# A change to a kernel

A Trainium2 kernel in Tile. Each change is traced through the code before it is run; then its result is given, and at the end why.

## The inputs

From the reference program:

~~~python
D_MODEL = 2048
BATCH = 1
SEQ = 256
DEPTH = 1
MEM_LEN = 256
N_BRANCH = 4
MIX_WIDTH = D_MODEL // 4
NSA_HEAD_DIM = 64
NSA_HEADS = MIX_WIDTH // NSA_HEAD_DIM
NSA_KV_GROUPS = 2
NSA_GQA = NSA_HEADS // NSA_KV_GROUPS
NSA_N_BRANCH = 3
NSA_CMP_LEN = 32
NSA_CMP_STRIDE = 16
NSA_SEL_BLOCK = 64
NSA_N_SEL = 16
NSA_WINDOW = 512
NSA_Q_BLOCK = 128
NSA_FORCE_SCORE = 1e6
HGRN_HEAD_DIM = 128
HGRN_HEADS = MIX_WIDTH // HGRN_HEAD_DIM
HGRN_CHUNK = 64
HGRN_F_MIN = 1e-6
POOL_WINDOWS = (2, 4, 8, 16)
POOL_GROUPS = 4
POOL_GROUP_DIM = MIX_WIDTH // POOL_GROUPS
SG_CHUNK = 128
SG_HEADS = 4
SG_HEAD_DIM = MIX_WIDTH // SG_HEADS
X_HEADS = 4
X_HEAD_DIM = 128
X_WIDTH = X_HEADS * X_HEAD_DIM
D_FF = 5632
CONV_WIDTH = 3
LN_EPS = 1e-5
NEG_INF = -1e30
DEEPNORM_ALPHA = (2 * DEPTH) ** 0.25
DEEPNORM_BETA = (8 * DEPTH) ** -0.25
W_IN_COLS = sum(IN_SPLITS)
N_MEM = 256
MLSTM_WIDTH = D_MODEL // 2
MLSTM_HEADS = 4
MLSTM_HEAD_DIM = MLSTM_WIDTH // MLSTM_HEADS
MLSTM_CHUNK = 64
def setup_inputs(seed=0):
    out = dict(first_inputs(seed))
    for name, value in second_inputs(seed + 1).items():
        if name != "x":
            out[name + "_2"] = value
    return out
def setup_inputs(seed=0):
    import zlib
    import numpy as np
    out = dict(_drawn_inputs(seed))
    spreads = {}
    factors = {'nsa_cmp_pos': 2.89,
     'hgrn_norm_g': 6.471,
     'pool_scale': 4.862,
     'sg_ln_g': 8.0,
     'sg_ln_b': 8.0,
     'sg_b': 5.568,
     'mem_ln_g': 8.0,
     'mem_ln_b': 7.231,
     'ffn_conv_b': 8.0,
     'conv_b_2': 8.0,
     'mh_g_2': 8.0,
     'rel_bias_2': 3.138}
    for name, (base, spread) in spreads.items():
        noise = np.random.default_rng([zlib.crc32(name.encode()), seed]).standard_normal(out[name].shape)
        drawn = base * np.exp(spread * noise) if base else spread * noise
        out[name] = jnp.asarray(drawn.astype(out[name].dtype))
    for name, factor in factors.items():
        out[name] = (out[name] * factor).astype(out[name].dtype)
    return out
~~~

## The kernel

This version passes the check below. Parts that the changes do not touch are left out, as marked.

~~~python
import math
from contextlib import ExitStack, contextmanager
import numpy as np
import concourse.bass as bass
import concourse.tile as tile
from concourse import mybir
F32 = mybir.dt.float32
F32R = mybir.dt.float32r
I32 = mybir.dt.int32
AF = mybir.ActivationFunctionType
ALU = mybir.AluOpType
AX = mybir.AxisListType
PSUM = bass.MemoryType.PSUM
P = 128
S = 256
D = 2048
KD = D // P
DFF = 5632
ALPHA = 2.0 ** 0.25
# ... lines 20 to 26 stand in the diff
CO = {}
def host_constants():
    p = np.arange(128)[:, None]
    parts = []
    off = 0
    def add(name, a):
        nonlocal off
        full = np.zeros((128, a.shape[1]), np.float32)
        full[: a.shape[0]] = a
        CO[name] = (off, a.shape[1])
        off += a.shape[1]
        parts.append(full)
    add("ident", np.eye(128, dtype=np.float32))
    dist = 128 + p - np.arange(256)[None, :]
    add("anti", np.eye(128, dtype=np.float32)[::-1])
    add("dist", np.where(dist >= 0, -dist, NEG).astype(np.float32))
    slopes = 2.0 ** -(np.arange(1, 9))
    ends = np.arange(15) * 16 + 31
    cb = np.zeros((128, 2, 8, 15))
    fl = np.zeros((128, 2))
    for t in range(2):
        dc = (t * 128 + p) - ends[None, :]
        for h in range(8):
            cb[:, t, h] = np.where(dc >= 0, -slopes[h] * dc, NEG)
        fl[:, t] = (dc >= 0).any(1)
    cb = cb.reshape(128, 2, 4, 2, 15).transpose(0, 3, 1, 2, 4)
    add("cmpb", cb.reshape(128, -1).astype(np.float32))
    add("flag", np.repeat(fl, 4, 1).astype(np.float32))
    add("scan", np.tile((np.arange(256) % 64 != 0).astype(np.float32)[None], (128, 1)))
# ... lines 56 to 59 left out
    add("triu", (p <= q).astype(np.float32))
# ... lines 61 to 88 left out
        return self.h[k // 4][:, k % 4], self.l[k // 4][:, k % 4]
class Kern:
    def __init__(self, ctx, tc, a, out, dbg=None):
        self.ctx, self.tc, self.nc, self.a, self.out = ctx, tc, tc.nc, a, out
        self.dbg = dbg or {}
        self.pool = ctx.enter_context(tc.tile_pool(name="main", bufs=1))
        self.ps = ctx.enter_context(tc.tile_pool(name="psum", bufs=1, space=PSUM))
        self.dram = ctx.enter_context(tc.tile_pool(name="dram", bufs=1, space=bass.MemoryType.DRAM))
# ... lines 97 to 102 stand in the diff
        self.bg.append(gen)
        self.born[id(gen)] = len(self.late)
        return gen
    def put_off(self, f):
        self.late.append([f, 0])
    def flush(self, age=0):
        while self.late and self.late[0][1] >= age:
            f, _ = self.late.pop(0)
            for g in self.born:
                self.born[g] = max(0, self.born[g] - 1)
            f()
    def step(self, gen):
        try:
            next(gen)
        except StopIteration:
            self.bg.remove(gen)
    def tick(self):
        for x in self.late:
            x[1] += 1
        self.flush(2)
        ok = [g for g in self.bg[:2] if self.born[id(g)] == 0]
# ... lines 124 to 126 left out
    def finish(self, *gens):
        self.flush()
        for g in gens:
            while g in self.bg:
                self.step(g)
    def dump(self, name, ap, sl=None):
        if name in self.dbg:
            d = self.dbg[name]
            self.nc.gpsimd.dma_start(d if sl is None else d[sl], ap)
    def b4(self, shape=None, dt=F32, name="b4"):
        return self.pool.tile(shape or [P, 2, 512], dt, name=name, tag="b4", bufs=NB4)
    def sm(self, shape, name, bufs=2, dt=F32):
        return self.cur.tile(shape, dt, name=name, tag=name, bufs=bufs)
    def com(self, shape, name, bufs=2, dt=F32):
        return self.pool.tile(shape, dt, name=name, tag=name, bufs=bufs)
# ... lines 142 to 151 left out
    def f32(self, ap):
        return ap.bitcast(F32)
    def split(self, src, h, l, scale=None):
        nc = self.nc
        if scale is None:
            nc.scalar.copy(h, src)
            nc.vector.tensor_tensor(l, src, self.f32(h), op=ALU.subtract)
        else:
            nc.scalar.mul(h, src, scale)
            nc.vector.scalar_tensor_tensor(l, src, scale, self.f32(h), op0=ALU.mult, op1=ALU.subtract)
    def new_split(self, ng, name):
        return Split([self.b4([P, 4, S], F32R, name + "h") for _ in range(ng)],
                     [self.b4([P, 4, S], F32R, name + "l") for _ in range(ng)])
    def wload(self, w, c0, ncol, kg, nk=4):
        with self.tc.high_priority():
            return self._wload(w, c0, ncol, kg, nk)
    def _wload(self, w, c0, ncol, kg, nk):
        nc = self.nc
# ... lines 170 to 176 stand in the diff
            wl = self.pool.tile([P, 2, W], F32R, name="wl", tag="wl", bufs=NHL)
            nc.scalar.copy(wh[:, :, :ncol], raw[:, h:h + 2, :ncol])
            nc.vector.tensor_tensor(wl[:, :, :ncol], raw[:, h:h + 2, :ncol], self.f32(wh)[:, :, :ncol], op=ALU.subtract)
# ... lines 180 to 192 stand in the diff
        for t in range(2):
            ts = slice(t * P, (t + 1) * P)
            for i, (k, wh, wl) in enumerate(ws):
# ... lines 196 to 205 stand in the diff
                    cb(t, accs[t])
    def gemm_T(self, x, w, nk, c0, segs, cb, rows=None):
        nc = self.nc
        ncol = max(o + n for o, n in segs)
        o0 = min(o for o, n in segs)
        wide = max(ncol, rows[0] + rows[1]) if rows else ncol
        accs = [self.psg(name=f"acc{t}")[:, :ncol - o0] for t in range(2)]
        ra = self.pst([P, S], "rowacc") if rows else None
        ev = self.b4(name="ev")
        for ws, first, last in self.weights(w, nk, c0, wide):
            self.tok_products(accs, x, ws, slice(o0, ncol), first, last)
            if rows:
                rs = slice(rows[0], rows[0] + rows[1])
                d = ra[:rows[1]]
                for i, (k, wh, wl) in enumerate(ws):
# ... lines 221 to 227 stand in the diff
                nc.scalar.copy(ev[:, t, :ncol - o0], accs[t])
            if rows:
                rows[2](ra[:rows[1]])
            def late():
                for b in range(0, len(segs), 2):
                    p = self.pst([P, 2, S], "pT")
                    for t in range(2):
                        for i, (o, n) in enumerate(segs[b:b + 2]):
                            self.tr(p[:n, i, t * P:(t + 1) * P], ev[:, t, o - o0:o - o0 + n])
                    cb(b // 2, p)
            self.put_off(late)
    def tr(self, out, in_):
        n = in_.shape[0]
        self.nc.tensor.transpose(out, in_, self.ident[:n, :n])
    def to_split(self, tok, h, l, scale=None):
        p = self.pst([P, 2, S], "ptr")
        for k in range(2):
            for t in range(2):
                self.tr(p[:, k, t * P:(t + 1) * P], tok(t)[:, k * P:(k + 1) * P])
# ... lines 247 to 262 stand in the diff
            return ap.rearrange("(k p) -> k p", p=P)
        ln = [("mem", a["mem_ln_g"], a["mem_ln_b"]), ("mix", a["ln_mix_g"][0], a["ln_mix_b"][0]),
              ("x", a["ln_x_g"][0], a["ln_x_b"][0]), ("ffn", a["ln_ffn_g"][0], a["ln_ffn_b"][0]),
              ("n0", a["ln_g_2"][0, 0], a["ln_b_2"][0, 0]), ("n1", a["ln_g_2"][0, 1], a["ln_b_2"][0, 1])]
        self.lnrow = {n: (g, b) for n, g, b in ln}
        self.lnrow["n2"] = (a["ln_g_2"][0, 2], a["ln_b_2"][0, 2])
        groups = [[("hlb", a["hgrn_lb_logits"].rearrange("l (h p) -> (l h) p", p=P), 4),
                   ("pscale", rows(a["pool_scale"][0]), 4)]]
        for i in range(2):
            g = []
            for n, gg, bb in ln[3 * i:3 * i + 3]:
                g += [("g_" + n, rows(gg), KD), ("b_" + n, rows(bb), KD)]
            groups.append(g)
        nf = DFF // P
        groups.append([(f"fcw{j}", rows(a["ffn_conv_w"][0, j]), nf) for j in range(2)])
        groups.append([("fcw2", rows(a["ffn_conv_w"][0, 2]), nf), ("fcb", rows(a["ffn_conv_b"][0]), nf)])
        groups.append([(f"mcw{j}", rows(a["conv_w_2"][0, j]), 16) for j in range(4)] + [("mcb", rows(a["conv_b_2"][0]), 16)])
        self.vec = {}
        for g in groups:
            r = self.com([P, P], "cvrow", 2)
# ... lines 283 to 291 left out
            nc.vector.tensor_copy(t, p[:, :o])
            o = 0
            for n, ap, k in g:
                self.vec[n] = t[:, o:o + k]
                o += k
    def rstd(self, out, var):
        nc = self.nc
# ... lines 299 to 316 stand in the diff
        for c in range(4):
            for k2 in range(2):
                p = self.pst([P, 2, S], "lnp")
                y = self.com([P, 2, S], "tmp2")
                for k in range(2):
                    for t in range(2):
                        self.tr(p[:, k, t * P:(t + 1) * P], r[c][:, t, (k2 * 2 + k) * P:(k2 * 2 + k + 1) * P])
                for k in range(2):
                    kk = c * 4 + k2 * 2 + k
                    if k == 0:
                        nc.scalar.activation(y[:, k], p[:, k], AF.Identity, scale=gc[:, kk:kk + 1], bias=bc[:, kk:kk + 1])
# ... lines 328 to 330 left out
                self.split(y, x.h[c][:, k2 * 2:k2 * 2 + 2], x.l[c][:, k2 * 2:k2 * 2 + 2])
                yield
    def ln_tok(self, r, which):
        nc = self.nc
        for c in range(4):
            gb = self.load_gb(which, c)
            yield
            yield
            for t in range(2):
                nc.vector.tensor_tensor(r[c][:, t], r[c][:, t], gb[:, 0], op=ALU.mult)
                nc.vector.tensor_tensor(r[c][:, t], r[c][:, t], gb[:, 1], op=ALU.add)
            yield
    def load_gb(self, which, c):
        nc = self.nc
        g, b = self.lnrow[which]
        gb = self.b4([P, 2, 512], name="gb")
        cs = slice(c * 512, (c + 1) * 512)
        nc.gpsimd.dma_start(gb[:, 0], g[cs].partition_broadcast(P))
        nc.gpsimd.dma_start(gb[:, 1], b[cs].partition_broadcast(P))
# ... lines 350 to 373 stand in the diff
            x = self.b4(name=name)
            (eng or self.nc.sync).dma_start(x, src[:, c * 512:(c + 1) * 512].rearrange("(t p) c -> p t c", p=P))
            res.append(x)
        return res
    def transpose_all(self, tok, x):
        for c in range(4):
            for k2 in range(2):
                self.to_split(lambda t: tok[c][:, t, k2 * 256:(k2 + 1) * 256],
                              x.h[c][:, k2 * 2:k2 * 2 + 2], x.l[c][:, k2 * 2:k2 * 2 + 2])
            yield
    def nsa(self, x0, w_in, br):
        nc, a, cst = self.nc, self.a, self.cst
# ... lines 386 to 388 left out
        self.gemm_T(x0, w_in, KD, 0, SEGS, cb_q)
# ... lines 390 to 405 left out
        self.gemm_T(x0, w_in, KD, 512, SEGS, cb1)
        def cb2(b, ps):
# ... lines 408 to 410 left out
            else:
                nc.scalar.activation(th, ps[:24, 0], AF.Tanh, scale=0.5)
        self.gemm_T(x0, w_in, KD, 1024, [(0, P), (P, P), (256, 24)], cb2)
        return q, kvc, kd, vT, th
    def nsa_attn(self, st, br):
        nc, a, cst = self.nc, self.a, self.cst
        q, kvc, kd, vT, th = st
# ... lines 418 to 446 left out
        for kv in range(2):
            for g in range(2):
                src = cx[:, kv, g].rearrange("p (b i two) -> p b i two", two=2, i=8)[:, :, :, 0]
                for ab in range(2):
                    nc.vector.tensor_tensor(xab[:, ab, kv, g], src,
# ... lines 452 to 477 left out
        for par in range(2):
# ... lines 479 to 484 left out
            nc.vector.tensor_tensor(s1, sc, cst["cmpb"][:, par * 120:(par + 1) * 120].rearrange("p (h c) -> p h c", h=8), op=ALU.add)
            mx = self.sm([P, 8], "ncm")
            nc.vector.tensor_reduce(mx, s1, axis=AX.X, op=ALU.max)
            nc.vector.tensor_tensor(s1, s1, mx.unsqueeze(2).to_broadcast([P, 8, 15]), op=ALU.subtract)
# ... lines 489 to 491 left out
            nc.vector.tensor_tensor(mx, mx, cst["flag"], op=ALU.mult)
            mv = mx.rearrange("p (t j) -> p t j", t=2)
            nc.vector.tensor_tensor(mv, mv, gate[:, :, :, 0].rearrange("p t (j o) -> p t j o", o=2)[:, :, :, par], op=ALU.mult)
            nc.vector.tensor_tensor(s1, s1, mx.unsqueeze(2).to_broadcast([P, 8, 15]), op=ALU.mult)
            pc.append(s1)
        yield
        def scores(h):
# ... lines 499 to 502 left out
            for t in range(2):
                nk = (t + 1) * P
                sc = self.pst([P, 2, nk])
                for b in range(2):
                    nc.tensor.matmul(sc[:, b], q[hs, j, t * P:(t + 1) * P], kd[hs, b, g, 0:nk], start=True, stop=True)
                s = self.sm([P, 2, nk], f"ns{t}", 2)
                dm = cst["dist"][:, 256 - nk:256].unsqueeze(1).to_broadcast([P, 2, nk])
# ... lines 510 to 513 left out
                for b in range(2):
                    nc.scalar.activation(s[:, b], s[:, b], AF.Exp, bias=mx[:, b:b + 1], accum_out=sm[:, b:b + 1])
# ... lines 516 to 519 left out
                pr.append(s)
            return pr
        def transposes(h, pr):
            hb, j = h % 2, h // 2
            pT = []
            for b in range(2):
# ... lines 526 to 531 left out
                pT.append(pt)
# ... lines 533 to 581 left out
    def hgrn(self, st, br):
        nc, a, cst = self.nc, self.a, self.cst
# ... lines 584 to 609 left out
            nc.vector.tensor_tensor_scan(b[:, h], cst["scan"], lf[:, h], 0.0, op0=ALU.mult, op1=ALU.add)
# ... lines 611 to 616 left out
        def level(li, zl, zr):
            for t in range(2):
                ps = self.pst([P, 4, P])
                ts = slice(t * P, (t + 1) * P)
# ... lines 621 to 624 left out
        for li, m in enumerate((1, 2, 4, 8, 16, 32, 64)):
# ... lines 626 to 629 left out
            nb = 4 * S // (2 * m)
# ... lines 631 to 644 left out
        for c in range(2):
            cs = slice(c * 64, c * 64 + 64)
# ... lines 647 to 666 left out
        for t in range(2):
# ... lines 668 to 674 left out
            sq = self.com([P, 512], "tmp2", 2)
# ... lines 676 to 679 left out
        nc.gpsimd.tensor_tensor(ms, ms, self.nhalf.rearrange("p (t h) -> p t h", t=2), op=ALU.pow)
# ... lines 681 to 687 left out
        for k2 in range(2):
            self.to_split(lambda t: o[:, t, k2 * 256:(k2 + 1) * 256], br.h[1][:, k2 * 2:k2 * 2 + 2],
                          br.l[1][:, k2 * 2:k2 * 2 + 2], 0.5)
    def pool_mix(self, x0, w_in, br):
        nc, a, cst = self.nc, self.a, self.cst
        c = self.b4([P, 4, S], name="pc")
        def cb(b, ps):
            nc.vector.tensor_copy(c[:, 2 * b:2 * b + 2], ps)
        self.gemm_T(x0, w_in, KD, 3352, SEGS, cb)
        return c
    def pool_out(self, c, br):
        nc, a, cst = self.nc, self.a, self.cst
# ... lines 700 to 705 left out
        for gi in range(4):
# ... lines 707 to 711 left out
            nc.vector.tensor_tensor(fix, nxt[:, gi, 0:16], cst["pool"][:, gi * 16:(gi + 1) * 16], op=ALU.mult)
            mean = self.sm([P, S], "pmean", 2)
            nc.vector.scalar_tensor_tensor(mean, nxt[:, gi], 1.0 / (2 * w), c[:, gi], op0=ALU.mult, op1=ALU.subtract)
            nc.vector.tensor_tensor(mean[:, 0:16], fix, c[:, gi, 0:16], op=ALU.subtract)
# ... lines 716 to 724 left out
    def gelu2(self, out, src, n):
        nc = self.nc
        c0 = math.sqrt(2.0 / math.pi)
        u = self.com([P, 512], "tmp2", 2)
        xs = self.com([P, 512], "tmp3", 2)
        nc.scalar.copy(xs[:, :n], src)
# ... lines 731 to 733 left out
        nc.scalar.activation(u[:, :n], u[:, :n], AF.Tanh, scale=c0)
        nc.vector.scalar_tensor_tensor(out, u[:, :n], 1.0, xs[:, :n], op0=ALU.add, op1=ALU.mult)
    def sgu(self, x0, w_in, br):
        nc, a, cst = self.nc, self.a, self.cst
        u = self.b4(name="su")
        v = self.b4(name="sv")
        st = self.sm([P, 2, 6], "sst", 1)
        def cb_u(t, ps):
            self.gelu2(u[:, t], ps, 512)
        def cb_v(t, ps):
            self.gelu2(v[:, t], ps, 512)
            nc.vector.tensor_scalar_mul(v[:, t], v[:, t], 0.5)
            nc.vector.bn_stats(st[:, t], v[:, t])
        self.gemm_B(x0, w_in, KD, 4376, 512, cb_v)
        self.gemm_B(x0, w_in, KD, 3864, 512, cb_u)
        return u, v, st
    def sgu_out(self, s3, br):
        nc, a, cst = self.nc, self.a, self.cst
        u, v, st = s3
        mv = self.sm([P, 2, 2], "smv", 1)
        rs = self.sm([P, 2], "srs", 1)
        for t in range(2):
            nc.vector.bn_aggr(mv[:, t], st[:, t])
        self.rstd(rs, mv[:, :, 1])
# ... lines 758 to 761 left out
        for t in range(2):
            nc.vector.tensor_scalar(v[:, t], v[:, t], mv[:, t, 0:1], rs[:, t:t + 1], op0=ALU.subtract, op1=ALU.mult)
# ... lines 764 to 768 left out
        ws, wm, bs = wsm[:, 0], wsm[:, 1], bst[:, 0]
        nc.gpsimd.dma_start(ws, a["sg_w"][0].rearrange("g q p -> q g p"))
# ... lines 771 to 773 left out
        for g in range(4):
            self.tr(pw[:, g], ws[:, g])
        nc.vector.tensor_tensor(wm, pw, cst["triu"].unsqueeze(1).to_broadcast([P, 4, P]), op=ALU.mult)
        uT = self.b4([P, 4, S], name="suT")
        for k2 in range(2):
            yield
            p = self.pst([P, 2, S])
            for k in range(2):
                for t in range(2):
                    self.tr(p[:, k, t * P:(t + 1) * P], u[:, t, (k2 * 2 + k) * P:(k2 * 2 + k + 1) * P])
            nc.scalar.copy(uT[:, 2 * k2:2 * k2 + 2], p)
# ... lines 785 to 794 left out
    def merge(self, x0, w_in, br, mixT):
        nc, a = self.nc, self.a
        for c in range(4):
            th = []
            for n in range(4):
                g = self.b4(name="mg")
                def cb(t, ps, g=g):
                    nc.scalar.activation(g[:, t], ps, AF.Tanh, scale=0.5)
                self.gemm_B(x0, w_in, KD, 4888 + n * D + c * 512, 512, cb)
                th.append(g)
            if c == 0:
                self.finish(*list(self.bg))
            mix = th[0]
            for n in range(4):
                sub = Split([br.h[n]], [br.l[n]])
                def cb(t, ps, n=n):
# ... lines 811 to 813 left out
                self.gemm_B(sub, a["w_branch"][0, n], 4, c * 512, 512, cb)
            def fin(mix=mix, c=c):
                yield
                yield
                for k2 in range(2):
                    self.to_split(lambda t: mix[:, t, k2 * 256:(k2 + 1) * 256],
                                  mixT.h[c][:, k2 * 2:k2 * 2 + 2], mixT.l[c][:, k2 * 2:k2 * 2 + 2], 0.5)
                    yield
            last = self.spawn(fin())
        self.finish(last)
    def proj_residual(self, x, w, nk, r, alpha=True, last=True, order=None):
        nc = self.nc
        stats = self.com([P, 2, 4, 6], "stats", 2) if last else None
        for c in range(4):
            def cb(t, ps, c=c):
                if alpha:
                    nc.vector.scalar_tensor_tensor(r[c][:, t], r[c][:, t], ALPHA, ps, op0=ALU.mult, op1=ALU.add)
                else:
# ... lines 832 to 838 stand in the diff
        def softmax(h):
            ps = []
            for t in range(2):
                sc = scores(h, t)
                mx = self.sm([P, 1], "xmx", 4)
                nc.vector.tensor_reduce(mx, sc, axis=AX.X, op=ALU.max, negate=True)
                nc.vector.tensor_scalar_mul(mx, mx, scale)
                p = self.sm([P, S], "xp", 4)
                sm = self.sm([P, 1], "xsum", 4)
                nc.scalar.activation(p, sc, AF.Exp, bias=mx, scale=scale, accum_out=sm)
                nc.vector.reciprocal(sm, sm)
                nc.vector.tensor_scalar_mul(p, p, sm)
                ps.append(p)
# ... lines 852 to 862 left out
        for i in range(n + 2):
            if i >= 2:
# ... lines 865 to 867 left out
                pT = pts.pop(h)
# ... lines 869 to 875 left out
            if 1 <= i <= n:
                h = heads[i - 1]
                pts[h] = transposes(prs.pop(h))
# ... lines 879 to 883 left out
    def xattn1_k(self, memT):
        nc, a = self.nc, self.a
        k = self.b4([P, 4, S], name="xk")
        self.gemm_T(memT, a["xattn_k"][0], KD, 0, SEGS,
                    lambda b, ps: nc.scalar.copy(k[:, 2 * b:2 * b + 2], ps))
        return k
    def xattn1_v(self, memT):
        nc, a = self.nc, self.a
        v = self.b4(name="xv")
        self.gemm_B(memT, a["xattn_v"][0], KD, 0, 512, lambda t, ps: nc.scalar.copy(v[:, t], ps))
        return v
    def xattn1(self, x, k, v):
        nc, a = self.nc, self.a
        q = self.b4([P, 4, S], name="xq")
        self.gemm_T(x, a["xattn_q"][0], KD, 0, SEGS,
                    lambda b, ps: nc.vector.tensor_copy(q[:, 2 * b:2 * b + 2], ps))
        o = self.new_split(1, "xo")
# ... lines 901 to 904 left out
        return o, self.spawn(self.attention(range(4), 128 ** -0.5, scores, lambda h, m, d: v[:, m, h * P:(h + 1) * P],
                                            lambda h: [(o.h[0][:, h], o.l[0][:, h])]))
    def ffn(self, r, chunk, w_out):
        todo = None
        stats = None
        for si, cs in enumerate(FF_SLICES):
            hid = self.new_split(len(cs), "hid")
            for ci, c in enumerate(cs):
# ... lines 913 to 916 left out
            def todo(si=si, cs=cs, hid=hid):
                return self.proj_residual(hid, w_out[cs[0] * 512:(cs[-1] + 1) * 512], 4 * len(cs), r,
                                          alpha=(si == 0), last=(si == len(FF_SLICES) - 1))
        self.flush()
        return todo()
    def ffn1(self, x, r):
# ... lines 923 to 926 left out
        def chunk(c, hh, hl):
            gs = self.b4([P, 4, S], name="fg")
            def cb_g(b, ps):
                for i in range(2):
                    k = c * 4 + b * 2 + i
                    y = gs[:, b * 2 + i]
                    nc.scalar.activation(y, ps[:, i], AF.Identity, scale=cw[2][:, k:k + 1], bias=cbv[:, k:k + 1])
# ... lines 934 to 936 left out
                th = self.com([P, 512], "tmp2", 2)
                thv = th.rearrange("p (a s) -> p a s", a=2)
                nc.scalar.activation(thv, yb, AF.Tanh, scale=0.5)
# ... lines 940 to 944 left out
            self.gemm_T(x, w_in, KD, c * 512, SEGS, cb_g)
            self.gemm_T(x, w_in, KD, DFF + c * 512, SEGS, cb_u)
        return self.ffn(r, chunk, a["ffn_out"][0])
    def ffn2(self, x, r):
        nc, a = self.nc, self.a
        w1, w3 = a["w1_2"][0], a["w3_2"][0]
        def chunk(c, hh, hl):
            gs = self.b4(name="fg")
            def cb_g(t, ps):
                th = self.com([P, 512], "tmp2", 2)
                nc.scalar.activation(th, ps, AF.Tanh, scale=0.5)
# ... lines 956 to 958 left out
            def late():
                for k2 in range(2):
                    self.to_split(lambda t: gs[:, t, k2 * 256:(k2 + 1) * 256],
                                  hh[:, 2 * k2:2 * k2 + 2], hl[:, 2 * k2:2 * k2 + 2], 0.5)
            self.gemm_B(x, w1, KD, c * 512, 512, cb_g)
            self.gemm_B(x, w3, KD, c * 512, 512, cb_u)
            self.put_off(late)
        return self.ffn(r, chunk, a["w2_2"][0])
    def rel_bias(self, res):
# ... lines 968 to 971 left out
        o, w = CO["onehot"]
        oh = self.b4([33, w], name="oh")
        nc.gpsimd.dma_start(oh, a["const_f"][0:33, o:o + w])
# ... lines 975 to 982 left out
        o, w2 = CO["anti"]
        anti = self.sm([P, P], "anti", 1)
        nc.gpsimd.dma_start(anti, a["const_f"][:, o:o + w2])
        for i in range(2):
            hk = self.b4([P, 4, S], name="relH")
            src = dr[4 * i:4 * i + 4]
            nc.gpsimd.dma_start(hk, bass.AP(src.tensor, offset=src.offset, ap=[[1, P], [w, 4], [1, S]]))
# ... lines 990 to 997 left out
    def dilated(self, x, w, yT):
        nc, a = self.nc, self.a
        segs = SEGS
        rel = [self.b4([P, 4, S], name="relT") for _ in range(2)]
        gen = self.spawn(self.rel_bias(rel))
# ... lines 1003 to 1006 left out
        gb = self.sm([8, 1], "gateb", 1)
        nc.gpsimd.dma_start(gb, a["gate_b_2"].rearrange("l g -> g l"))
        self.gemm_T(x, w, KD, 4096, [(8 + i * P, P) for i in range(4)],
                    lambda b, ps: nc.scalar.copy(q[0][:, 2 * b:2 * b + 2], ps),
                    (0, 8, lambda ps: nc.vector.tensor_scalar_add(gif, ps, gb)))
        self.gemm_T(x, w, KD, 4616, segs, lambda b, ps: nc.scalar.copy(q[1][:, 2 * b:2 * b + 2], ps))
        for i in range(2):
            self.gemm_T(x, w, KD, 5128 + i * 512, segs, lambda b, ps, i=i: nc.scalar.copy(k[i][:, 2 * b:2 * b + 2], ps))
# ... lines 1015 to 1018 left out
    def dilated_attn(self, q, k, v, rel, yT):
        nc = self.nc
        scale = 128 ** -0.5
        parts = ((0, slice(0, 128)), (1, slice(128, 384)))
        def scores(h):
# ... lines 1024 to 1032 left out
            for t, sl in parts:
                nc.vector.tensor_reduce(mx[:, t:t + 1], s[:, sl], axis=AX.X, op=ALU.max, negate=True)
                nc.scalar.activation(s[:, sl], s[:, sl], AF.Exp, bias=mx[:, t:t + 1], accum_out=sm[:, t:t + 1])
# ... lines 1036 to 1046 left out
        def values(h, pT):
# ... lines 1048 to 1052 left out
            self.split(po, yT.h[2 + i][:, j], yT.l[2 + i][:, j])
        prs, pts = {}, {}
        for n in range(10):
            if n >= 2:
                values(n - 2, pts.pop(n - 2))
            if 1 <= n <= 8:
                pts[n - 1] = transposes(prs.pop(n - 1))
# ... lines 1060 to 1063 left out
    def mlstm_gates(self, res):
        nc, a = self.nc, self.a
        gif = self.gif
        o_, w_ = CO["scan128"]
        sc128 = self.sm([4, S], "mscan", 1)
        nc.gpsimd.dma_start(sc128, a["const_f"][0:4, o_:o_ + w_])
        o_, w_ = CO["sel"]
        sel = self.sm([4, 4, P], "msel", 1)
        nc.gpsimd.dma_start(sel, a["const_f"][0:4, o_:o_ + w_].rearrange("p (h t) -> p h t", h=4))
        o_, w_ = CO["mneg"]
        mneg = self.sm([P, P], "mneg", 1)
        nc.gpsimd.dma_start(mneg, a["const_f"][:, o_:o_ + w_])
        p = self.pst([4, S])
        nc.tensor.matmul(p, self.ident[0:8, 4:8], gif, start=True, stop=True)
# ... lines 1078 to 1081 left out
        nc.scalar.activation(e, e, AF.Exp, scale=-1.0)
        nc.scalar.activation(e, e, AF.Ln, bias=1.0)
        nc.vector.tensor_tensor(fr, fr, e, op=ALU.subtract)
# ... lines 1085 to 1088 left out
        nc.vector.tensor_tensor(av, gif[0:4], Pc, op=ALU.subtract)
# ... lines 1090 to 1108 left out
        nc.scalar.activation(em, cv[:, 3:5], AF.Exp, scale=-1.0)
        res.update(G=G, sel=sel, mneg=mneg, cv=cv, em=em)
    def mlstm_head(self, h, gt, qk, v, hn):
        nc = self.nc
        i, hh = h // 2, h % 2
        G, sel, mneg, cv, em = (gt[n] for n in ("G", "sel", "mneg", "cv", "em"))
# ... lines 1115 to 1117 left out
        nc.tensor.matmul(pg[:, 0:128], self.ident, mneg, start=False, stop=False, skip_group_check=True)
        nc.tensor.matmul(pg[:, 256:384], self.ident, mneg, start=False, stop=True, skip_group_check=True)
        W = self.sm([P, 384], "mW", 2)
        for c, src in ((0, 0), (1, 2), (2, 1)):
            nc.scalar.activation(W[:, c * P:(c + 1) * P], pg[:, c * P:(c + 1) * P], AF.Exp, scale=-1.0, bias=cv[:, src, h:h + 1])
# ... lines 1123 to 1131 left out
        for t in range(2):
# ... lines 1133 to 1141 left out
            st = self.sm([P, 6], "mst", 2)
            mv = self.sm([P, 2], "mmv", 2)
            nc.vector.bn_stats(st, pn[:, 0:256])
            nc.vector.bn_aggr(mv, st)
            nc.vector.tensor_tensor(r[:, 1:2], r[:, 0:1], r[:, 0:1], op=ALU.mult)
            nc.vector.tensor_scalar(r[:, 1:2], mv[:, 1:2], r[:, 1:2], EPS, op0=ALU.mult, op1=ALU.add)
            nc.gpsimd.tensor_tensor(r[:, 1:2], r[:, 1:2], self.nhalf[:, 0:1], op=ALU.pow)
            nc.vector.tensor_tensor(r[:, 2:3], r[:, 0:1], r[:, 1:2], op=ALU.mult)
            nc.vector.tensor_scalar(hn[i][:, t, hh * 256:hh * 256 + 256], pn[:, 0:256], mv[:, 0:1], r[:, 2:3],
                                    op0=ALU.subtract, op1=ALU.mult)
            yield
    def mlstm_out(self, i, ot, hn, mg, yT):
# ... lines 1154 to 1158 left out
        for k2 in range(2):
            self.to_split(lambda t: hn[i][:, t, k2 * 256:(k2 + 1) * 256], yT.h[i][:, k2 * 2:k2 * 2 + 2],
                          yT.l[i][:, k2 * 2:k2 * 2 + 2], 0.5)
            yield
    def mlstm(self, x, w, yT):
# ... lines 1164 to 1167 left out
        gt = {}
        gates = self.spawn(self.mlstm_gates(gt))
        for i in range(4):
            def cb(b, ps, i=i):
                for jj in range(2):
                    k = i * 4 + b * 2 + jj
                    y = qk[i][:, b * 2 + jj]
                    nc.scalar.activation(y, ps[:, jj], AF.Identity, scale=tap[3][:, k:k + 1], bias=cbv[:, k:k + 1])
# ... lines 1176 to 1178 left out
                th = self.com([P, 512], "tmp2", 2)
                thv = th.rearrange("p (a s) -> p a s", a=2)
                nc.scalar.activation(thv, yb, AF.Tanh, scale=0.5)
                nc.vector.scalar_tensor_tensor(yb, thv, 1.0, yb, op0=ALU.add, op1=ALU.mult)
            self.gemm_T(x, w, KD, i * 512, SEGS, cb)
        self.finish(gates)
        v = [self.pool.tile([P, 4, 257], F32, name=f"mv{t}", tag=f"mv{t}", bufs=1) for t in range(2)]
# ... lines 1186 to 1192 left out
        for i in range(2):
            def cb_v(t, ps, i=i):
                nc.vector.tensor_copy(v[t][:, 2 * i:2 * i + 2, 0:256], ps.rearrange("p (h d) -> p h d", h=2))
            self.gemm_B(x, w, KD, 2048 + i * 512, 512, cb_v)
            heads += [self.spawn(self.mlstm_head(2 * i + j, gt, qk, v, hn)) for j in range(2)]
        for i in range(2):
            self.gemm_B(x, w, KD, 3072 + i * 512, 512,
                        lambda t, ps, i=i: nc.scalar.activation(ot[i][:, t], ps, AF.Tanh, scale=0.5))
            self.finish(*heads[2 * i:2 * i + 2])
            self.spawn(self.mlstm_out(i, ot, hn, mg, yT))
    def xattn2_k(self, memT, h):
        nc, a = self.nc, self.a
        k = self.b4([P, 4, S], name="x2k")
        self.gemm_T(memT, a["xk_2"][0], KD, h * 512, SEGS,
                    lambda b, ps: nc.scalar.copy(k[:, 2 * b:2 * b + 2], ps))
        return k
    def xattn2_v(self, memT, h):
        nc, a = self.nc, self.a
# ... lines 1211 to 1217 stand in the diff
            q = self.b4([P, 4, S], name="x2q")
            self.gemm_T(x, a["xq_2"][0], KD, h * 512, SEGS,
                        lambda b, ps, q=q: nc.vector.tensor_copy(q[:, 2 * b:2 * b + 2], ps))
            def scores(h, t, q=q):
                sc = self.pst([P, S])
                for d in range(4):
# ... lines 1224 to 1233 stand in the diff
        mem2T = self.new_split(4, "mem2")
        return mem2T, self.transpose_all(m2, mem2T)
# ... lines 1236 to 1250 stand in the diff
            self.spawn(self.nsa_attn(st, br))
            st = self.hgrn_in(x0, w_in)
            self.spawn(self.hgrn(st, br))
            st = self.sgu(x0, w_in, br)
            self.spawn(self.sgu_out(st, br))
            st = self.pool_mix(x0, w_in, br)
            self.spawn(self.pool_out(st, br))
            self.merge(x0, w_in, br, mixT)
        for n in range(4):
            self.dump(f"br{n}", self.f32(br.h[n]))
        with self.phase("p2"):
            r = self.load_tok(a["x"][0], "r")
            mt = self.load_tok(a["mem"][0], "mt")
            memT = self.new_split(4, "mem")
            def mem_norm():
                mst = self.com([P, 2, 4, 6], "mstats", 1)
# ... lines 1267 to 1271 left out
            g = self.spawn(mem_norm())
            stats = self.proj_residual(mixT, a["w_mix_out"][0], KD, r)
            self.finish(g)
            x1 = self.new_split(4, "x1")
            g = self.spawn(self.ln_T(r, stats, "mix", x1))
            xk = self.xattn1_k(memT)
            xv = self.xattn1_v(memT)
            self.finish(g)
            g = self.spawn(self.ln_tok(r, "mix"))
            mem2T, gm = self.mem2_session()
            self.spawn(gm)
            o, ga = self.xattn1(x1, xk, xv)
            self.finish(gm, g)
            k2 = [self.xattn2_k(mem2T, 0)]
            self.finish(ga)
            self.dump_tok("x1", r)
            stats = self.proj_residual(o, a["xattn_o"][0], 4, r)
            x2 = self.new_split(4, "x2")
            g = self.spawn(self.ln_T(r, stats, "x", x2))
            k2.append(self.xattn2_k(mem2T, 1))
            v2 = [self.xattn2_v(mem2T, 0)]
            self.finish(g)
            g = self.spawn(self.ln_tok(r, "x"))
            stats = self.ffn1(x2, r)
            self.finish(*list(self.bg))
            mem2T, gm = self.mem2_session()
            self.spawn(gm)
            self.finish(gm)
            x3 = self.new_split(4, "x3")
            g = self.spawn(self.ln_T(r, stats, "ffn", x3))
# ... lines 1302 to 1327 stand in the diff
            g = self.spawn(self.ln_T(r, stats, "n1", x5))
            self.finish(g)
            self.spawn(self.ln_tok(r, "n1"))
            stats = self.ffn2(x5, r)
            self.finish(*list(self.bg))
            self.ln_final(r, stats, "n2", [self.load_gb("n2", c) for c in range(4)])
    def dump_tok(self, name, r):
        for c in range(4):
            self.dump(name, r[c], c)
# ... lines 1337 to 1339 left out
_INS = [
# ... lines 1341 to 1344 left out
    "w_out_2", "xq_2", "xk_2", "xv_2", "xo_2", "w1_2", "w3_2", "w2_2", "ln_g_2", "ln_b_2",
]
def kernel(**inputs):
# ... lines 1348 to 1352 left out
    host["const_f"], host["const_i"] = cf, ci
# ... lines 1354 to 1362 left out
~~~

## The check

Each version is built for the chip and then run in the instruction-level simulator with its race detector on. The run must end, and the outputs must be finite and agree with the reference within bounds. A version can fail by a data race, a semaphore race, a deadlock, NaN or inf, wrong values, a read of memory that it has not written, or a refusal by the build. The simulator fills memory that was never written with NaN and refuses most reads of bytes that still belong to an earlier tile. Tile gives a tile its slot at its first write; tiles of one tag take their slots in the order in which the code first writes them, while other ready work may be reordered; a deadlock over slots is found when the kernel is built. The race detector takes semaphore waits and drains, with what follows from them, as order. Queue order serves between TensorE's matmuls and transposes, except in the row-tile case below; on another engine it does not order a compute instruction's write after an earlier compute instruction's read, whatever the distance. It also counts as data races, when nothing orders them, two engines on one PSUM bank and 32-partition quadrant, reads included; two matmuls from different row tiles of one tiling mode into one bank and quadrant; and two Pool instructions in which different Q7 cores both read or both write the same 16 partitions, the cores being counted from each operand's start partition. A wait on an engine's compute instruction covers its earlier compute instructions. Most reads of SBUF or PSUM bytes last written under another tensor's name are refused, padding included.

## Change 1, to the kernel above

~~~diff
--- before.py
+++ after.py
@@ -20,7 +20,7 @@
 EPS = 1e-5
 NEG = -1e30
 SEGS = [(i * P, P) for i in range(4)]
-FF_SLICES = [[0]] + [[i, i + 1] for i in range(1, 11, 2)]
+FF_SLICES = [[i, i + 1] for i in range(0, 10, 2)] + [[10]]
 NB4 = 28
 NRAW = 3
 NHL = 3
@@ -97,6 +97,9 @@
         self.cur = None
         self.bg = []
         self.turn = 0
+        self.cst = {}
+        self.pre = None
+        self.need = {}
         self.late = []
         self.born = {}
     def spawn(self, gen):
@@ -170,7 +173,10 @@
         W = 520
         raw = self.pool.tile([P, 4, W], F32, name="raw", tag="raw", bufs=NRAW)
         k0 = kg * 512
-        nc.sync.dma_start(raw[:, :nk, :ncol], w[k0:k0 + nk * P, c0:c0 + ncol].rearrange("(k p) c -> p k c", p=P))
+        src = w[k0:k0 + nk * P, c0:c0 + ncol].rearrange("(k p) c -> p k c", p=P)
+        for i in range(0, nk, 2 if self.pre else nk):
+            e = i + 2 if self.pre else nk
+            nc.sync.dma_start(raw[:, i:e, :ncol], src[:, i:e])
         res = []
         for h in range(0, nk, 2):
             wh = self.pool.tile([P, 2, W], F32R, name="wh", tag="wh", bufs=NHL)
@@ -180,13 +186,18 @@
             for kk in range(2):
                 res.append((kg * 4 + h + kk, wh[:, kk], wl[:, kk]))
         return res
-    def weights(self, w, nk, c0, ncol, order=None):
+    def weights(self, w, nk, c0, ncol, order=None, tail=False):
         n = 0
         for kg in order or range((nk + 3) // 4):
+            if self.pre:
+                self.pre(kg)
+            if kg in self.need:
+                self.finish(*self.need.pop(kg))
             ws = self.wload(w, c0, ncol, kg, min(4, nk - kg * 4))
-            for i in range(0, len(ws), 2):
-                n += 2
-                yield ws[i:i + 2], n == 2, n == nk
+            st = 4 if tail and n + len(ws) == nk else 2
+            for i in range(0, len(ws), st):
+                n += st
+                yield ws[i:i + st], n == st, n == nk
                 self.tick()
     def tok_products(self, accs, x, ws, cs, first, last):
         nc = self.nc
@@ -196,10 +207,10 @@
                 xh, xl = x.ap(k)
                 nc.tensor.matmul(accs[t], xh[:, ts], wh[:, cs], start=(first and i == 0), stop=False)
                 nc.tensor.matmul(accs[t], xh[:, ts], wl[:, cs], start=False, stop=False)
-                nc.tensor.matmul(accs[t], xl[:, ts], wh[:, cs], start=False, stop=(last and i == 1))
-    def gemm_B(self, x, w, nk, c0, ncol, cb, order=None):
+                nc.tensor.matmul(accs[t], xl[:, ts], wh[:, cs], start=False, stop=(last and i == len(ws) - 1))
+    def gemm_B(self, x, w, nk, c0, ncol, cb, order=None, tail=False):
         accs = [self.psg(name=f"acc{t}")[:, :ncol] for t in range(2)]
-        for ws, first, last in self.weights(w, nk, c0, ncol, order):
+        for ws, first, last in self.weights(w, nk, c0, ncol, order, tail):
             self.tok_products(accs, x, ws, slice(0, ncol), first, last)
             if last:
                 for t in range(2):
@@ -221,7 +232,7 @@
                     xh, xl = x.ap(k)
                     nc.tensor.matmul(d, wh[:, rs], xh, start=(first and i == 0), stop=False)
                     nc.tensor.matmul(d, wl[:, rs], xh, start=False, stop=False)
-                    nc.tensor.matmul(d, wh[:, rs], xl, start=False, stop=(last and i == 1))
+                    nc.tensor.matmul(d, wh[:, rs], xl, start=False, stop=(last and i == len(ws) - 1))
             if not last:
                 continue
             for t in range(2):
@@ -247,16 +258,12 @@
         self.split(p, h, l, scale)
     def consts(self):
         nc, a = self.nc, self.a
-        self.cst = {}
-        nm = ("ident", "dist", "cmpb", "flag", "scan", "pool", "triu")
-        for n in nm:
+        for n in ("dist", "cmpb", "flag", "scan", "pool", "triu"):
             o, w = CO[n]
             t = self.pool.tile([P, w], F32, name="c_" + n, tag="c_" + n, bufs=1)
             nc.gpsimd.dma_start(t, a["const_f"][:, o:o + w])
             self.cst[n] = t
-        self.ident = self.cst["ident"]
-        self.nhalf = self.pool.tile([P, 8], F32, name="nhalf")
-        nc.gpsimd.memset(self.nhalf, -0.5)
+            yield
     def vec_loads(self):
         nc, a = self.nc, self.a
         def rows(ap):
@@ -299,18 +306,19 @@
         n = var.shape[-1]
         nc.vector.tensor_scalar_add(out, var, EPS)
         nc.gpsimd.tensor_tensor(out, out, self.nhalf[:, :n], op=ALU.pow)
+    def row_stats(self, stats, t):
+        mv = self.com([P, 2], "lnmv", 4)
+        rs = self.com([P, 1], "lnrs", 4)
+        self.nc.vector.bn_aggr(mv, stats[:, t].rearrange("p c s -> p (c s)"))
+        self.rstd(rs, mv[:, 1:2])
+        return mv, rs
     def ln_T(self, r, stats, which, x):
         nc = self.nc
         gc, bc = self.vec["g_" + which], self.vec["b_" + which]
-        mv = self.com([P, 2, 2], "lnmv")
-        rs = self.com([P, 2], "lnrs")
         for t in range(2):
-            nc.vector.bn_aggr(mv[:, t], stats[:, t].rearrange("p c s -> p (c s)"))
-        self.rstd(rs, mv[:, :, 1])
-        for c in range(4):
-            for t in range(2):
-                nc.vector.tensor_scalar(r[c][:, t], r[c][:, t], mv[:, t, 0:1], rs[:, t:t + 1],
-                                        op0=ALU.subtract, op1=ALU.mult)
+            mv, rs = self.row_stats(stats, t)
+            for c in range(4):
+                nc.vector.tensor_scalar(r[c][:, t], r[c][:, t], mv[:, 0:1], rs, op0=ALU.subtract, op1=ALU.mult)
         yield
         yield
         yield
@@ -350,24 +358,20 @@
         return gb
     def ln_final(self, r, stats, which, gbs):
         nc = self.nc
-        mv = self.com([P, 2, 2], "lnmv")
-        rs = self.com([P, 2], "lnrs")
         for t in range(2):
-            nc.vector.bn_aggr(mv[:, t], stats[:, t].rearrange("p c s -> p (c s)"))
-        self.rstd(rs, mv[:, :, 1])
-        nb = self.com([P, 2], "lnnb")
-        nc.vector.scalar_tensor_tensor(nb, mv[:, :, 0], -1.0, rs, op0=ALU.mult, op1=ALU.mult)
-        for c in range(4):
-            gb = gbs[c]
-            for t in range(2):
-                if (c + t) % 2:
-                    nc.scalar.activation(r[c][:, t], r[c][:, t], AF.Identity, scale=rs[:, t:t + 1], bias=nb[:, t:t + 1])
-                    nc.vector.tensor_tensor(r[c][:, t], r[c][:, t], gb[:, 0], op=ALU.mult)
-                    nc.gpsimd.tensor_tensor(r[c][:, t], r[c][:, t], gb[:, 1], op=ALU.add)
+            mv, rs = self.row_stats(stats, t)
+            nb = self.com([P, 1], "lnnb")
+            nc.vector.scalar_tensor_tensor(nb, mv[:, 0:1], -1.0, rs, op0=ALU.mult, op1=ALU.mult)
+            for c in range(4):
+                gb, y = gbs[c], r[c][:, t]
+                if c % 2:
+                    nc.scalar.activation(y, y, AF.Identity, scale=rs, bias=nb)
+                    nc.vector.tensor_tensor(y, y, gb[:, 0], op=ALU.mult)
+                    nc.gpsimd.tensor_tensor(y, y, gb[:, 1], op=ALU.add)
                 else:
-                    nc.vector.scalar_tensor_tensor(r[c][:, t], r[c][:, t], mv[:, t, 0:1], gb[:, 0], op0=ALU.subtract, op1=ALU.mult)
-                    nc.vector.scalar_tensor_tensor(r[c][:, t], r[c][:, t], rs[:, t:t + 1], gb[:, 1], op0=ALU.mult, op1=ALU.add)
-                nc.sync.dma_start(self.out[0, t * P:(t + 1) * P, c * 512:(c + 1) * 512], r[c][:, t])
+                    nc.vector.scalar_tensor_tensor(y, y, mv[:, 0:1], gb[:, 0], op0=ALU.subtract, op1=ALU.mult)
+                    nc.vector.scalar_tensor_tensor(y, y, rs, gb[:, 1], op0=ALU.mult, op1=ALU.add)
+                nc.sync.dma_start(self.out[0, t * P:(t + 1) * P, c * 512:(c + 1) * 512], y)
     def load_tok(self, src, name, eng=None):
         res = []
         for c in range(4):
@@ -832,7 +836,7 @@
                     nc.vector.tensor_tensor(r[c][:, t], r[c][:, t], ps, op=ALU.add)
                 if last:
                     nc.vector.bn_stats(stats[:, t, c], r[c][:, t])
-            self.gemm_B(x, w, nk, c * 512, 512, cb, order)
+            self.gemm_B(x, w, nk, c * 512, 512, cb, order, last and c == 3)
         return stats
     def attention(self, heads, scale, scores, vt, outs, ready=lambda h: True):
         nc = self.nc
@@ -1211,7 +1215,7 @@
         v = self.b4(name="x2v")
         self.gemm_B(memT, a["xv_2"][0], KD, h * 512, 512, lambda t, ps: nc.scalar.copy(v[:, t], ps))
         return v
-    def xattn2(self, x, k, v, mem2T):
+    def xattn2(self, x, k, v):
         nc, a = self.nc, self.a
         o = self.new_split(4, "x2o")
         for h in range(4):
@@ -1224,10 +1228,9 @@
                     nc.tensor.matmul(sc, q[:, d, t * P:(t + 1) * P], k[h][:, d], start=(d == 0), stop=(d == 3))
                 return sc
             self.spawn(self.attention([h], 512 ** -0.5, scores, lambda h, m, d: v[h][:, m, d * P:(d + 1) * P],
-                                      lambda h: [(o.h[h][:, d], o.l[h][:, d]) for d in range(4)],
-                                      lambda h: len(v) > h))
-        v.append(self.xattn2_v(mem2T, 3))
-        self.finish(*list(self.bg))
+                                      lambda h: [(o.h[h][:, d], o.l[h][:, d]) for d in range(4)]))
+        self.flush()
+        self.need[3] = list(self.bg)
         return o
     def mem2_session(self):
         m2 = self.load_tok(self.a["mem_2"][0], "m2")
@@ -1236,15 +1239,26 @@
     def build(self):
         nc, a = self.nc, self.a
         w_in = a["w_in"][0]
-        with self.tc.high_priority():
-            x0 = self.new_split(4, "x0")
-            xt = self.load_tok(a["x"][0], "xt", nc.scalar)
-            self.consts()
-            for _ in self.transpose_all(xt, x0):
-                pass
+        x0 = self.new_split(4, "x0")
+        o, w = CO["ident"]
+        self.ident = self.pool.tile([P, w], F32, name="ident")
+        nc.scalar.dma_start(self.ident, a["const_f"][:, o:o + w])
+        self.nhalf = self.pool.tile([P, 8], F32, name="nhalf")
+        nc.gpsimd.memset(self.nhalf, -0.5)
+        def pre(c):
+            with self.tc.high_priority():
+                x = self.b4(name="xt")
+                nc.sync.dma_start(x, a["x"][0][:, c * 512:(c + 1) * 512].rearrange("(t p) c -> p t c", p=P))
+                for k2 in range(2):
+                    self.to_split(lambda t: x[:, t, k2 * 256:(k2 + 1) * 256],
+                                  x0.h[c][:, k2 * 2:k2 * 2 + 2], x0.l[c][:, k2 * 2:k2 * 2 + 2])
+            if c == 3:
+                self.pre = None
+        self.pre = pre
         br = self.new_split(4, "br")
         mixT = self.new_split(4, "mix")
         with self.phase("p1"):
+            self.spawn(self.consts())
             self.spawn(self.vec_loads())
             st = self.nsa(x0, w_in, br)
             self.finish(*list(self.bg))
@@ -1302,26 +1316,24 @@
             k2 += [self.xattn2_k(mem2T, h) for h in (2, 3)]
             self.finish(g)
         with self.phase("p3"):
-            self.spawn(self.ln_tok(r, "ffn"))
+            gt = self.spawn(self.ln_tok(r, "ffn"))
             yT = self.new_split(4, "y")
             w2 = a["w_in_2"][0]
             self.dilated(x3, w2, yT)
             self.mlstm(x3, w2, yT)
-            self.finish(*list(self.bg))
-            for n in range(4):
-                self.dump(f"yT{n}", self.f32(yT.h[n]))
-            self.dump_tok("x3", r)
+            self.flush()
+            self.need[1] = list(self.bg)
+            stats = self.proj_residual(yT, a["w_out_2"][0], KD, r, order=(2, 3, 0, 1))
         with self.phase("p4"):
             mem2T, gm = self.mem2_session()
             self.spawn(gm)
-            stats = self.proj_residual(yT, a["w_out_2"][0], KD, r, order=(2, 3, 0, 1))
             self.finish(gm)
             x4 = self.new_split(4, "x4")
             g = self.spawn(self.ln_T(r, stats, "n0", x4))
-            v2 += [self.xattn2_v(mem2T, h) for h in (1, 2)]
+            v2 += [self.xattn2_v(mem2T, h) for h in (1, 2, 3)]
             self.finish(g)
             self.spawn(self.ln_tok(r, "n0"))
-            o = self.xattn2(x4, k2, v2, mem2T)
+            o = self.xattn2(x4, k2, v2)
             self.dump_tok("x4", r)
             stats = self.proj_residual(o, a["xo_2"][0], KD, r)
             x5 = self.new_split(4, "x5")
~~~

### Trace

1. The diff, in its order:
   - `FF_SLICES` becomes five pairs and a final `[10]`.
   - `__init__` gains `cst`, `pre` and `need`.
   - `_wload` splits the `raw` DMA in two while `self.pre` is set.
   - `weights` calls `pre`, pops `need`, and can yield four k-tiles with `tail`.
   - `tok_products` and the row product take `stop` from `len(ws) - 1`.
   - `consts` becomes a generator without `ident` and `nhalf`.
   - `row_stats` is new; `ln_T` and `ln_final` work per token tile (tags `lnmv`, `lnrs`, `lnnb`).
   - `proj_residual` passes `tail`.
   - `xattn2` loses the late v; its drain becomes `need[3]`.
   - `build` loads x inside the first GEMM.
   - p3 replaces its drain with `need[1]` and takes in the output projection.
   - p4 computes v 1 to 3 together.

2. Slices. Old: 1 + 5×2 = 11 chunks. New: 5×2 + 1 = 11, covering 0 to 10. The last projection has rows `w_out[5120:5632]` and `nk` = 4. `alpha=(si == 0)` still falls once, on slice 0. The call of `todo` inside the loop is in left-out lines, so its dependence on `ci` is not visible. The old list also had a one-chunk slice, though at the front.

3. Accumulation flags. For `nk` = 16 without tail, n = 2, 4, ..., 16; first at 2, last at 16. With tail, the last group has n = 12 on entry, 12 + 4 == 16, st = 4, and the yield has first `4 == 16`... corrected: n becomes 16, first is `16 == 4`, false, and last is true. For `nk` = 4: n = 4, first `4 == 4`, last `4 == 4`, both true. `start` needs i == 0 and `stop` needs i == 3, one each per accumulator. The two `acc` tiles are distinct PSUM tiles. This is consistent.

4. Does a four-tile yield need more `wh`/`wl` slots? `_wload` already writes both pairs before returning, that is 2 of `NHL` = 3 slots. The longer hold still leaves the third slot, and releases depend on matmuls already traced. No cycle follows.

5. Start-up. In `nsa`, the first `gemm_T` reaches `weights` with kg = 0: `pre(0)` loads `xt`, transposes with `self.ident`, and writes `x0.h[0]`, `x0.l[0]` fully (k2 = 0 and 1). `_wload` then loads `raw[:, 0:2]` and `raw[:, 2:4]`; together these cover 4 k rows. At kg = 3 `pre` sets itself to None after writing chunk 3, so that load is whole. Every x0 chunk is written in code order before its products. `ident` is written by a DMA on the Activation queue before any `tr`, and Tile puts the semaphore between them.

6. Is any constant read before its load? `consts` writes one per step; `self.finish(*list(self.bg))` after `nsa` drains it before `nsa_attn`, `hgrn` and the others. The dict is the same object that `cst = self.cst` picks up. The printed parts of `nsa` read no `cst` entry; its callbacks are partly left out. `nhalf` is set before all of them by a Pool memset.

7. Statistics. `row_stats` gives `mv` [P, 2] and `rs` [P, 1]; `rstd` has n = 1 and uses `nhalf[:, :1]`. Four slots serve two tiles per norm. `ln_final`: `nb` = -mean·rs, and the ScalarE form gives y·rs + nb, the same as before. The operands are SBUF fp32 [P, 1] scalars, which the Trainium skill's VectorE page allows per partition. The store follows the last write of each `y`, ordered by Tile.

8. Slots of b4 in p4. Old, at `xattn2`: r 4, mem2T 8, x4 8, k 4, v 3 = 27, plus `ev` = 28 = `NB4`; the transposes of both halves can run ahead into PSUM, free `ev`, and then q fits. New: mem2T is dead after v 3, so r 4 + x4 8 + k 4 + v 4 = 20, plus `ev`, q and o as heads finish. The pressure falls. While v 1 to 3 are made: r 4 + mem2T 8 + x4 8 + k 4 + v 4 = 28. A `gb` of `ln_tok` is written only after `self.finish(g)` and the spawn, when mem2T's readers are all traced and need nothing later. This fits exactly, without a cycle. p3 now projects before mem2T exists, which lowers its need too.

9. `need[3]`: the projection reads o.h[0] at kg 0, o.h[1] at kg 1, o.h[2] at kg 2, and only kg 3 drains. Are heads 0 to 2 traced by then? Each `gemm_T` gives 8 ticks, 32 in all, and each earlier kg 2 more. `ln_tok` takes 12 yields, 13 steps. Taking one step per tick, about 19 steps remain by kg 0 and 23 by kg 2. A one-head attention runs `range(n + 2)` = 3 rounds; at about four steps per head, three heads need 12. Head 2 is born after 24 ticks and has about ten more before kg 2. The exact yields and the stepping line are left out, but the margin is there. `ln_tok` itself is drained before the callback adds into r, since the callback comes after kg 3.

10. `need[1]` with order (2, 3, 0, 1): kg 2 and 3 read dilated outputs, kg 0 reads `mlstm_out(0)`, kg 1 follows the drain. `dilated_attn` has ten rounds and the 32 ticks of the four qk GEMMs plus 32 more, so it should be finished. `mlstm_out(0)` is spawned before the second gate GEMM: 8 ticks there and 4 in kg 2 and 3. Does it sit behind heads 2 and 3 in `self.bg[:2]`? If each head takes about four steps, heads 0 and 1 end during the second v GEMM (8 ticks), heads 2 and 3 during the first gate GEMM (8), and `mlstm_out(0)` then has 12 ticks for its few steps. If the heads yield more often, it would start only after `self.finish(*heads[2:4])` and have about half of 4 ticks, and kg 0 could read unwritten yT. The yields that decide are left out; the printed ones (one per t, one per k2) favour the first case.

11. `ln_tok` "ffn" has 13 steps, begun at the front of `bg` in p3, and the ticks of the six GEMMs in `dilated` finish it before the callback of c = 0 touches r. `flush` leaves no late closure over the phase's end, and generators using `self.cur` are all run within p3.

12. Weighing: products, flags, slots, constants and statistics close on printed lines. The riskiest access is the read of `yT.h[0]`/`yT.l[0]` at kg 0, where the order of tracing rests on tick counts; the ticks of the second gate GEMM in `self.gemm_B(x, w, KD, 3072 + i * 512, ...)` probably close it. The forecast is a pass, with a read of unwritten memory as the main alternative.

Verdict before the run: it passes the check (chance of passing: 64 in 100).

### Result

The version passed the check.

## Why change 1 passed

A near version deadlocked:

~~~text
DeadlockException: Deadlock detected!
Tile ev_17562 (needed by I-17761, InstTensorCopy from kernel.py::236) is waiting for a slot of tag 'b4' of pool 'main' (bufs=28); all of that tag's slots are held by mem2h_16371, mem2h_16372, mem2h_16373, mem2h_16374, mem2l_16375, mem2l_16376, mem2l_16377, mem2l_16378, r_5668, r_5670, r_5672, r_5674, x2k_13197, x2k_13407, x2k_7476, x2oh_17392, x2ol_17396, x2v_17012, x2v_17221, x2v_7686, x4h_17004, x4h_17005, x4h_17006, x4h_17007, x4l_17008, x4l_17009, x4l_17010, x4l_17011.
[cut]
~~~

From that version to this one (the hunks that bear on the fault; 2 others are left out):

~~~diff
--- before.py
+++ after.py
@@ -1213,5 +1216,5 @@
         self.gemm_B(memT, a["xv_2"][0], KD, h * 512, 512, lambda t, ps: nc.scalar.copy(v[:, t], ps))
         return v
-    def xattn2(self, x, k, v, mem2T):
+    def xattn2(self, x, k, v):
         nc, a = self.nc, self.a
         o = self.new_split(4, "x2o")
@@ -1226,8 +1229,7 @@
                 return sc
             self.spawn(self.attention([h], 512 ** -0.5, scores, lambda h, m, d: v[h][:, m, d * P:(d + 1) * P],
-                                      lambda h: [(o.h[h][:, d], o.l[h][:, d]) for d in range(4)],
-                                      lambda h: len(v) > h))
-        v.append(self.xattn2_v(mem2T, 3))
-        self.finish(*list(self.bg))
+                                      lambda h: [(o.h[h][:, d], o.l[h][:, d]) for d in range(4)]))
+        self.flush()
+        self.need[3] = list(self.bg)
         return o
     def mem2_session(self):
@@ -1315,24 +1317,22 @@
             self.finish(g)
         with self.phase("p3"):
-            self.spawn(self.ln_tok(r, "ffn"))
+            gt = self.spawn(self.ln_tok(r, "ffn"))
             yT = self.new_split(4, "y")
             w2 = a["w_in_2"][0]
             self.dilated(x3, w2, yT)
             self.mlstm(x3, w2, yT)
-            self.finish(*list(self.bg))
-            for n in range(4):
-                self.dump(f"yT{n}", self.f32(yT.h[n]))
-            self.dump_tok("x3", r)
+            self.flush()
+            self.need[1] = list(self.bg)
+            stats = self.proj_residual(yT, a["w_out_2"][0], KD, r, order=(2, 3, 0, 1))
         with self.phase("p4"):
             mem2T, gm = self.mem2_session()
             self.spawn(gm)
-            stats = self.proj_residual(yT, a["w_out_2"][0], KD, r, order=(2, 3, 0, 1))
             self.finish(gm)
             x4 = self.new_split(4, "x4")
             g = self.spawn(self.ln_T(r, stats, "n0", x4))
-            v2 += [self.xattn2_v(mem2T, h) for h in (1, 2)]
+            v2 += [self.xattn2_v(mem2T, h) for h in (1, 2, 3)]
             self.finish(g)
             self.spawn(self.ln_tok(r, "n0"))
-            o = self.xattn2(x4, k2, v2, mem2T)
+            o = self.xattn2(x4, k2, v2)
             self.dump_tok("x4", r)
             stats = self.proj_residual(o, a["xo_2"][0], KD, r)
~~~

The tight place is tag `b4` with `NB4` = 28. This version makes every v before attention: `v2 += [self.xattn2_v(mem2T, h) for h in (1, 2, 3)]`. So mem2T's last reader precedes the first `ev` of `xattn2`. There r 4, x4 8, k 4 and v 4 make 20 slots, leaving 8 for q, `ev`, the `gb` tiles of `ln_tok` and the first o pairs.

In the near version `v.append(self.xattn2_v(mem2T, 3))` followed the q GEMMs. The message lists mem2 8, r 4, k 3, v 3, x4 8 and one o pair 2, which is 28, so `ev_17562` had no slot. mem2T could not be released before the matmuls of v 3 had read it, and the code writes those after that `ev`; their accumulators likely queue behind the blocked GEMM's (the `psg` lines are left out). Likely the blocked GEMM is an early q one; the message does not name the head.

The deciding rule is stated under "The check" and agrees with the message: a slot is taken at first write, in code order within a tag. Tile gives it back only when all the accessors of its tile are done. The kernel before the change has the same late v and passed. Likely the timing of o's first write protected it, perhaps shifted by ticks such as those `tail` removes (not run).

The v3 hoist needs at most 28 slots while made: r 4, mem2T 8, x4 8, k 4 and v 4.

On a chip. No chip run of this version is shown, and a pass in the simulator leaves that open.

The trace in hindsight. The forecast was right. Step 8 decided it: mem2T is dead after v 3, and its counts of 20 and 28 recount correctly. Step 8's old total ("27, plus `ev`") leaves out the o pair that the message lists, and its "can run ahead into PSUM" rests on left-out PSUM slot counts. Step 12 then names the `yT.h[0]` read as riskiest, while the near run points to `b4`. Steps 9 and 10 guess yields per head, and step 2 rests on the left-out call of `todo`. The pass settles the doubts of 9 and 10 for the simulator: o and yT are written before the kg that reads them, with `need` draining the rest.

To carry over. When a GEMM is moved across other users of a full slot tag, list every tile alive at each later first write, outputs included, and check that the last reader of the largest group comes earlier in code order than the first write that needs its slots.
